# A change to a kernel

A Trainium2 kernel in Tile. Each change is traced through the code before it is run; then its result is given, and at the end why.

## The inputs

From the reference program:

~~~python
D_MODEL = 1024
BATCH = 1
SEQ = 1024
DEPTH = 1
DEC_BATCH = 8
DEC_SEQ = 8
PAST_LEN = 8192
PAGE_SIZE = 128
D_MIX = D_MODEL
D_A = D_MIX // 2
A_HEADS = 8
A_HEAD_DIM = D_A // A_HEADS
CHUNK = 128
D_B = D_MIX // 4
CONV_B = 31
D_C = D_MIX - D_A - D_B
CONV_C = 3
D_IN = 2 * D_A + 2 * D_B + 3 * D_C
D_FF = 4 * D_MODEL
EPS = 1e-6
kernel_name = "hybrid_chunkmlp_conformerconv_shortconv_step"
_first_inputs = setup_inputs
_narrow_inputs = setup_inputs
~~~

The reference program's inputs, by name, type and shape:

~~~text
x_prompt: float32 [1, 1024, 1024]
x_sample: float32 [8, 8, 1024]
state_conv_b: float32 [1, 8, 30, 256]
state_conv_c: float32 [1, 8, 2, 256]
norm1_g: float32 [1, 1024]
w_in: float32 [1, 1024, 2304]
a_ln_g: float32 [1, 512]
a_ln_b: float32 [1, 512]
a_ws: float32 [1, 8, 128, 128]
a_bias: float32 [1, 8, 128]
b_conv_w: float32 [1, 31, 256]
b_conv_b: float32 [1, 256]
b_ln_g: float32 [1, 256]
b_ln_b: float32 [1, 256]
c_conv_w: float32 [1, 3, 256]
w_out: float32 [1, 1024, 1024]
norm2_g: float32 [1, 1024]
w_ff1: float32 [1, 1024, 4096]
w_ff2: float32 [1, 4096, 1024]
norm_f_g: float32 [1024]
~~~

## The kernel

This version passes the check below. Parts that the changes do not touch are left out, as marked.

~~~python
from collections import deque
from contextlib import ExitStack
import concourse.bass as bass
import concourse.tile as tile
from concourse import mybir
from concourse._compat import with_exitstack
F32 = mybir.dt.float32
F32R = mybir.dt.float32r
AF = mybir.ActivationFunctionType
ALU = mybir.AluOpType
AX = mybir.AxisListType
P = 128
NT = 1088
NPR = 1024
CH = [(0, 384), (384, 384), (768, 320)]
KT = 8
CM = 384
EPS = 1e-6
RATE = 2.4
SEQ = list(range(26))
H = 272
G2 = 2 * H
PAD = 4
NCB = 30
NCC = 2
NSEQ = 8
TS = 8
GW = NCB + NPR + NSEQ * (NCB + TS)
XW = NCC + NPR + NSEQ * (NCC + TS)
C_G1, C_G2, C_GF, C_CB, C_LG, C_LB, C_WB, C_WC, C_AB = 0, 8, 16, 24, 26, 28, 30, 92, 98
NPAR = 102
@with_exitstack
def tile_trunk_step(ctx: ExitStack, tc: tile.TileContext, x, w, par, wst, wss, abias, lng, lnb, stb, stc,
                    y, nbp, ncp, nbs, ncs, nvs):
    nc = tc.nc
    pool = ctx.enter_context(tc.tile_pool(name="main", bufs=1))
    ring = ctx.enter_context(tc.tile_pool(name="ring", bufs=2))
    scr = ctx.enter_context(tc.tile_pool(name="scr", bufs=3))
    first = ctx.enter_context(ExitStack())
    psum = first.enter_context(tc.tile_pool(name="psum", bufs=8, space=bass.MemoryType.PSUM))
    dram = ctx.enter_context(tc.tile_pool(name="dram", bufs=1, space=bass.MemoryType.DRAM))
    ctx.enter_context(tc.manual_schedule())
    act, dve, gp, pe, sp = nc.scalar, nc.vector, nc.gpsimd, nc.tensor, nc.sync
    cnt = [0]
    def nm(s):
        cnt[0] += 1
        return f"{s}_{cnt[0]}"
    pairs = []
    def pair(i):
        return pairs[0].tile([P, 1024], F32, tag=f"pp{i % 4}", name=nm("pp"))
    turn = [0]
    at_bank = []
    def new_pair():
        turn[0] += 1
        return pair(turn[0])
    def bank():
        if pairs:
            return (pair(at_bank.pop(0)) if at_bank else new_pair())[:, :512]
        return psum.tile([P, 512], F32, tag="mm", name=nm("mm"))
    def scratch(dt=F32, n=CM):
        return scr.tile([P, CM], dt, tag="scr", name=nm("scr"))[:, :n]
    def f(ap):
        return ap.bitcast(F32)
    xr_dram = x.rearrange("(k p) t -> p k t", p=P)
    y_dram = y.rearrange("(k p) t -> p k t", p=P)
    parT = pool.tile([P, NPAR], F32, tag="par", name="parT")
    sp.dma_start(out=parT, in_=par)
    pexp = pool.tile([P, 13], F32, tag="pexp", name="pexp")
    means = pool.tile([P, 2], F32R, tag="means", name="means")
    mean1k = means[:, 0:1].to_broadcast([P, P])
    mean1k_f, mean256_f = (f(means[:, i:i + 1]).to_broadcast([P, P]) for i in range(2))
    rcmp = pool.tile([P, 34], F32, tag="rcmp", name="rcmp")
    rcol = pool.tile([P, 9], F32, tag="rcol", name="rcol")
    def pc(c, i):
        return parT[:, c + i:c + i + 1]
    def halves(a, hi, lo, lo_eng):
        act.activation(out=hi, in_=a, func=AF.Copy)
        lo_eng.tensor_tensor(out=lo, in0=a, in1=f(hi), op=ALU.subtract)
        return hi, lo
    def mean_rows(col, parts):
        n = parts[0].shape[1]
        st = bank()[:, :n]
        for i, a in enumerate(parts):
            pe.matmul(st, col, a, start=i == 0, stop=i == len(parts) - 1)
        return st
    def rstd_half(col, parts, tok, temp=scratch, how=None):
        n = tok[1]
        st = mean_rows(col, parts)
        sc = temp(F32, n)
        dve.transpose(out=sc, in_=st)
        return (how or rstd_pow)(tok, sc)
    def rstd_newton(tok, sc):
        t0, n = tok
        v = sc.rearrange("p (b j) -> p j b", j=32)
        m, r = v[:, 1], v[:, 2]
        y0 = rcmp[:, t0 // 32:(t0 + n) // 32]
        dve.tensor_scalar(out=m, in0=v[:, 0], scalar1=EPS, scalar2=None, op0=ALU.add)
        act.activation(out=r, in_=m, func=AF.Sqrt)
        dve.reciprocal(out=y0, in_=r)
        dve.tensor_tensor(out=r, in0=y0, in1=y0, op=ALU.mult)
        dve.scalar_tensor_tensor(out=r, in0=r, scalar=-0.5, in1=m, op0=ALU.mult, op1=ALU.mult)
        dve.scalar_tensor_tensor(out=y0, in0=r, scalar=1.5, in1=y0, op0=ALU.add, op1=ALU.mult)
    def rstd_pow(tok, sc):
        t0, n = tok
        b0, nb = t0 // 32, n // 32
        rc = rcmp[:, b0:b0 + nb]
        gp.tensor_scalar(out=rc, in0=sc[:, :n].rearrange("p (b j) -> p b j", j=32)[:, :, 0],
                         scalar1=EPS, scalar2=None, op0=ALU.add)
        gp.tensor_tensor(out=rc, in0=rc, in1=pexp[:, :nb], op=ALU.pow)
    def rstd_bcast(tok, out):
        t0, n = tok
        b0, nb = t0 // 32, n // 32
        dve.transpose(out=out.rearrange("p (b j) -> p b j", j=32),
                      in_=rcmp[:, b0:b0 + nb].unsqueeze(2).to_broadcast([P, nb, 32]))
    raws = {}
    wts = {}
    def load(i, tag="raw"):
        raws[i] = ring.tile([P, 1024], F32, tag=tag, name=nm("raw"))
        sp.dma_start(out=raws[i], in_=w[SEQ[i]])
    def split(i, lo_eng, hi_t=None, lo_t=None):
        raw = raws.pop(i)
        hi = ring.tile([P, 1024], F32R, tag="hi", name=nm("whi")) if hi_t is None else hi_t
        lo = ring.tile([P, 1024], F32R, tag="lo", name=nm("wlo")) if lo_t is None else lo_t
        act.activation(out=hi, in_=raw, func=AF.Copy)
        lo_eng.tensor_tensor(out=lo, in0=raw, in1=f(hi), op=ALU.subtract)
        wts[i] = (hi, lo)
    def mm3(ps, a, b, first, last, chain=False):
        (ah, al), (bh, bl) = a, b
        pe.matmul(ps, ah, bh, start=first, stop=False, skip_group_check=chain)
        pe.matmul(ps, ah, bl, start=False, stop=False, skip_group_check=chain)
        pe.matmul(ps, al, bh, start=False, stop=last, skip_group_check=chain)
    def hl(t, s):
        return t[0][:, s], t[1][:, s]
    xh = [pool.tile([P, NT], F32R, tag=f"ah{k}", name=f"xh{k}") for k in range(KT)]
    xl = [pool.tile([P, NT], F32R, tag=f"al{k}", name=f"xl{k}") for k in range(KT)]
    mix = pool.tile([P, 4, NT], F32, tag="cm", name="mix")
    rb = pool.tile([P, NT], F32, tag="rb", name="rb")
    XR = KT * CM
    bufA = pool.tile([P, 4352], F32, tag="cn", name="bufA")
    bufB = pool.tile([P, 4352], F32, tag="yh", name="bufB")
    bufV = pool.tile([P, 4352], F32R, tag="yl", name="bufV")
    wsS = pool.tile([P, 1088], F32R, tag="v", name="wsS")
# ... lines 143 to 156 left out
    wvh = [pool.tile([P, 1024], F32R, tag=f"yth{i}", name=f"wvh{i}") for i in range(4)]
    wvl = [pool.tile([P, 1024], F32R, tag=f"ytl{i}", name=f"wvl{i}") for i in range(4)]
    def x_load(c, k0, k1):
        t0, n = CH[c]
        sp.dma_start(out=xraw[c][:, k0:k1, :n], in_=xr_dram[:, k0:k1, t0:t0 + n])
    def x_split(c, k):
        t0, n = CH[c]
        src = xraw[c][:, k, :n]
        act.activation(out=xh[k][:, t0:t0 + n], in_=src, func=AF.Copy, scale=pc(C_G1, k))
        dve.scalar_tensor_tensor(out=xl[k][:, t0:t0 + n], in0=src, scalar=pc(C_G1, k),
                                 in1=f(xh[k][:, t0:t0 + n]), op0=ALU.mult, op1=ALU.subtract)
    def x_sq(c, k):
        n = CH[c][1]
        act.activation(out=xraw[c][:, k:k + 2, :n], in_=xraw[c][:, k:k + 2, :n], func=AF.Square)
    def x_sum(c):
        t0, n = CH[c]
        v = xraw[c]
        if c < 2:
            dve.tensor_reduce(out=rb[:, t0:t0 + n], in_=v[:, :, :n].rearrange("p k t -> p t k"), op=ALU.add, axis=AX.X)
            return
        return [lambda a=a, o=o: gp.tensor_tensor(out=o, in0=v[:, 0:a, :n] if a > 1 else v[:, 0, :n],
                                                  in1=v[:, a:2 * a, :n] if a > 1 else v[:, 1, :n], op=ALU.add)
                for a, o in ((4, v[:, 0:4, :n]), (2, v[:, 0:2, :n]), (1, rb[:, t0:t0 + n]))]
    def x_half(c):
        t0, n = CH[c]
        xpart[c] = halves(rb[:, t0:t0 + n], scratch(F32R, n), scratch(F32R, n), dve if c else gp)
    def x_stats(c):
        xpow[c] = rstd_half(mean1k, xpart.pop(c), CH[c], how=lambda tok, sc: lambda: rstd_pow(tok, sc))
    xpart = {}
    xpow = {}
    def x_rcol(c):
        t0 = CH[c][0]
        xpow.pop(c)()
        i0, b0 = 3 * c, t0 // 32
        for q in range(4):
            ps = slice(32 * q, 32 * q + 32)
            if c < 2:
                gp.tensor_copy(out=rcol[ps, i0:i0 + 3], in_=rcmp[ps, b0 + q:b0 + q + 9:4])
            else:
                gp.tensor_copy(out=rcol[ps, i0:i0 + 2], in_=rcmp[ps, b0 + q:b0 + q + 5:4])
                gp.tensor_copy(out=rcol[ps, i0 + 2:i0 + 3], in_=rcmp[ps, 30 + q:31 + q])
    VB = [0, 128, 256, 384, 512, 640, 768, 896, 960]
    vps = {}
    def v_mm(i, k):
        if i not in vps:
            vps[i] = bank()
        b = VB[i]
        s = slice(512 * (k % 2), 512 * (k % 2) + 512)
        mm3(vps[i], (xh[k][:, b:b + P], xl[k][:, b:b + P]), (wvh[k // 2][:, s], wvl[k // 2][:, s]),
            k == 0, k == KT - 1)
    def v_tile(i, mid=None, at=6):
        for k in range(KT):
            if k == at and mid:
                mid()
            v_mm(i, k)
    def v_gelu(i):
        r = i % 2
        vt, t = v32[r], bst[:, r]
        act.activation(out=vt, in_=vps.pop(i), func=AF.Gelu_apprx_tanh, scale=rcol[:, i:i + 1])
        dve.bn_stats(out=t[:, 0:6], in_=vt)
        dve.bn_aggr(out=t[:, 6:8], in_=t[:, 0:6])
        gp.tensor_scalar(out=t[:, 1:2], in0=t[:, 7:8], scalar1=EPS, scalar2=None, op0=ALU.add)
        gp.tensor_tensor(out=t[:, 1:2], in0=t[:, 1:2], in1=pexp[:, 0:1], op=ALU.pow)
        dve.scalar_tensor_tensor(out=vt, in0=vt, scalar=t[:, 6:7], in1=lngT, op0=ALU.subtract, op1=ALU.mult)
    def v_split(i):
        r = i % 2
        vt, t = v32[r], bst[:, r]
        act.activation(out=vh[r], in_=vt, func=AF.Copy, scale=t[:, 1:2])
        dve.scalar_tensor_tensor(out=vl[r], in0=vt, scalar=t[:, 1:2], in1=f(vh[r]), op0=ALU.mult, op1=ALU.subtract)
        if i == 8:
            dve.scalar_tensor_tensor(out=vt[64:128], in0=vt[64:128], scalar=t[64:128, 1:2], in1=lnbT[64:128],
                                     op0=ALU.mult, op1=ALU.add)
            sp.dma_start(out=nvs, in_=vt[64:128, :])
    def v_mix(i):
        r = i % 2
# ... lines 232 to 262 left out
    for kp in range(4):
        if kp == 0:
            raws[0] = ring.tile([P, 1024], F32, tag="raw", name="wv0")
            for k in range(2):
                sp.dma_start(out=raws[0][:, 512 * k:512 * k + 512], in_=w[0, :, 512 * k:512 * k + 512])
                x_load(0, k, k + 1)
        else:
# ... lines 270 to 273 left out
    wsr = ring.tile([P, 1024], F32, tag="raw", name="wsr")
    sp.dma_start(out=wsr, in_=wst)
    wsr2 = ring.tile([P, 1024], F32, tag="raw", name="wsr2")
    sp.dma_start(out=wsr2[64:128, :512], in_=wss)
    sp.dma_start(out=lngT, in_=lng.partition_broadcast(P))
    raw = raws.pop(0)
    for k in range(2):
        s = slice(512 * k, 512 * k + 512)
        dve.tensor_copy(out=wvh[0][:, s], in_=raw[:, s])
        (dve if k else gp).tensor_tensor(out=wvl[0][:, s], in0=raw[:, s], in1=f(wvh[0][:, s]), op=ALU.subtract)
# ... lines 284 to 318 left out
    for h in range(2):
        sp.dma_start(out=abT[64 * h:64 * h + 64], in_=abias[h].partition_broadcast(64))
    sp.dma_start(out=lnbT[64:128], in_=lnb.partition_broadcast(64))
    wv3 = wsr.rearrange("p (h t) -> p h t", h=8)
    gp.affine_select(out=wv3, in_=wv3, pattern=[[0, 8], [1, P]], channel_multiplier=-1, base=0,
                     compare_op=ALU.is_ge, fill=0.0)
    ws3 = wsr2[64:128, :512].rearrange("p (h t) -> p h t", h=8)
    gp.affine_select(out=ws3, in_=ws3, pattern=[[0, 8], [1, 64]], channel_multiplier=-1, base=0,
                     compare_op=ALU.is_ge, fill=0.0)
    act.activation(out=bufV[:, 2048:3072], in_=wsr, func=AF.Copy)
    gp.tensor_tensor(out=bufV[:, 3072:4096], in0=wsr, in1=f(bufV[:, 2048:3072]), op=ALU.subtract)
# ... lines 330 to 333 left out
    gp.tensor_tensor(out=wsS[64:128, 512:1024], in0=wsr2[64:128, :512], in1=f(wsS[64:128, 0:512]), op=ALU.subtract)
# ... lines 335 to 344 left out
        ps = bank()
# ... lines 346 to 381 left out
    for c in range(3):
        rstd_bcast(CH[c], rb[:, CH[c][0]:sum(CH[c])])
    bg = deque()
    credit = [0.0]
    def pop(n):
        credit[0] += n
        while credit[0] >= 1:
            credit[0] -= 1
            if bg:
                bg.popleft()()
            if bgs:
                bgs.popleft()()
    nxt = [4]
    lo_of = [gp]
    def ahead(j):
        if j + 1 < len(SEQ):
            split(j + 1, lo_of[0])
        if j + 3 < len(SEQ):
            load(j + 3)
    def job(body, now=True):
        j = nxt[0]
        nxt[0] += 1
        if now:
            ahead(j)
        body(wts.pop(j))
    def wsl(wt, k):
        return hl(wt, slice(P * k, P * k + P))
    def xs(c, k):
        t0, n = CH[c]
        return xh[k][:, t0:t0 + n], xl[k][:, t0:t0 + n]
    def in_job(evac, extra=None, npop=0):
        def body(wt):
            for c in range(3):
                t0, n = CH[c]
                ps = bank()
                for k in range(KT):
                    mm3(ps[:, :n], wsl(wt, k), xs(c, k), k == 0, k == KT - 1)
                if extra:
                    extra(c)
                evac(c, ps[:, :n], slice(t0, t0 + n), n)
                pop(npop)
        job(body)
    late = [lambda: (v_gelu(7), v_split(6), v_mix(5)), lambda: (v_gelu(8), v_split(7), v_mix(6)),
            lambda: (v_split(8), v_mix(7))]
    glu = gbuf = None
    accs = [None, None]
    stmp = []
    bgs = deque()
    def g_sl(ft, c):
        t0, n = CH[c]
        m = min(n, NPR - t0)
        out = [(slice(0, m), glu[:, ft, NCB + t0:NCB + t0 + m])]
        if t0 + n > NPR:
            out.append((slice(m, n), glu[:, ft, NCB + NPR:].rearrange("p (n t) -> p n t", n=NSEQ)[:, :, NCB:]))
        return out
    def x_sl(cx, ft, c):
        t0, n = CH[c]
        m = min(n, NPR - t0)
        out = [(slice(0, m), cx[:, ft, NCC + t0:NCC + t0 + m])]
        if t0 + n > NPR:
            out.append((slice(m, n), cx[:, ft, NCC + NPR:].rearrange("p (n t) -> p n t", n=NSEQ)[:, :, NCC:]))
        return out
    def shaped(ap, dst):
        return ap if len(dst.shape) == 2 else ap.rearrange("p (n t) -> p n t", n=NSEQ)
# ... lines 446 to 449 left out
        def tap(j):
            w, src, d = pc(C_WB, 31 * ft + j), glu[:, ft, j:j + NPR], dst[:, :NPR]
            if j:
                dve.scalar_tensor_tensor(out=d, in0=src, scalar=w, in1=d, op0=ALU.mult, op1=ALU.add)
            else:
                dve.tensor_scalar(out=d, in0=src, scalar1=w, scalar2=pc(C_CB, ft), op0=ALU.mult, op1=ALU.add)
        def tap_s(j):
            w, src = pc(C_WB, 31 * ft + j), smp[:, :, j:j + TS]
            if j:
                t = stmp[j % 4].rearrange("p (n t) -> p n t", n=NSEQ)
                act.activation(out=t, in_=src, func=AF.Copy, scale=w)
                gp.tensor_tensor(out=sd, in0=sd, in1=t, op=ALU.add)
            else:
                act.activation(out=sd, in_=src, func=AF.Identity, scale=w, bias=pc(C_CB, ft))
# ... lines 464 to 466 left out
    def make_glu():
        nonlocal glu, gbuf
        gbuf = pool.tile([P, 2 * GW + NT + 256], F32, tag="cn", name="gbuf")
        glu = gbuf[:, :2 * GW].rearrange("p (f t) -> p f t", f=2)
        accs[0] = gbuf[:, 2 * GW:2 * GW + NT]
        stmp.extend(gbuf[:, 2 * GW + NT + 64 * i:2 * GW + NT + 64 * i + 64] for i in range(4))
        stbd = stb.rearrange("(f p) n t -> p f n t", p=P)
        for ft in range(2):
            gp.memset(glu[:, ft, 0:NCB], 0.0)
            sp.dma_start(out=glu[:, ft, NCB + NPR:].rearrange("p (n t) -> p n t", n=NSEQ)[:, :, :NCB], in_=stbd[:, ft])
    def g_evac(ft):
        def ev(c, ps, s, n):
            sc = scratch()
            dve.tensor_tensor(out=sc[:, :n], in0=ps, in1=rb[:, s], op=ALU.mult)
            act.activation(out=sc[:, :n], in_=sc[:, :n], func=AF.Sigmoid)
            for m, d in g_sl(ft, c):
                gp.tensor_tensor(out=d, in0=shaped(sc[:, m], d), in1=shaped(rb[:, s][:, m], d), op=ALU.mult)
        return ev
    def a_evac(ft):
        def ev(c, ps, s, n):
            for m, d in g_sl(ft, c):
                dve.tensor_tensor(out=d, in0=shaped(ps[:, m], d), in1=d, op=ALU.mult)
        return ev
    ya = [None, None]
    yb = [None, None]
    yc = [None, None]
    def u_evac(ut):
        def ev(c, ps, s, n):
            sc = scratch()
            dve.tensor_tensor(out=sc[:, :n], in0=ps, in1=rb[:, s], op=ALU.mult)
            act.activation(out=sc[:, :n], in_=sc[:, :n], func=AF.Gelu_apprx_tanh)
            gp.tensor_tensor(out=sc[:, :n], in0=sc[:, :n], in1=mix[:, ut, s], op=ALU.mult)
            act.activation(out=ya[0][:, ut, s], in_=sc[:, :n], func=AF.Copy)
            gp.tensor_tensor(out=ya[1][:, ut, s], in0=sc[:, :n], in1=f(ya[0][:, ut, s]), op=ALU.subtract)
        return ev
    def g0_body(wt):
        done = []
        for c in range(3):
            t0, n = CH[c]
            ps = bank()
            for k in range(KT):
                mm3(ps[:, :n], wsl(wt, k), xs(c, k), k == 0, k == KT - 1)
            late[c]()
            done.append((c, ps[:, :n], slice(t0, t0 + n), n))
        make_glu()
        for a in done:
            g_evac(0)(*a)
    job(g0_body)
    in_job(a_evac(0), extra=lambda c: v_mix(8) if c == 0 else None)
    conv31(0)
    in_job(g_evac(1), npop=RATE)
    in_job(a_evac(1), npop=RATE)
    accs[1] = pool.tile([P, NT], F32, tag="v", name="acc1")
# ... lines 520 to 524 left out
    def tails(buf, hist, seq, smp):
        sp.dma_start(out=seq, in_=buf[:, :, NPR:NPR + hist])
        for ft in range(2):
            sp.dma_start(out=smp[:, ft],
                         in_=buf[:, ft, hist + NPR:].rearrange("p (n t) -> p n t", n=NSEQ)[:, :, TS:TS + hist])
    ya[0] = pool.tile([P, 4, NT], F32R, tag="yh", name="yah")
    ya[1] = pool.tile([P, 4, NT], F32R, tag="yl", name="yal")
# ... lines 532 to 535 left out
    CX = 2 * XW
    cbuf = pool.tile([P, CX + NT], F32, tag="cm", name="cbuf")
    cx = cbuf[:, :CX].rearrange("p (f t) -> p f t", f=2)
    c3 = [cbuf[:, CX:CX + NT], None]
    lnm, lnq = gbuf[:, 0:CM], gbuf[:, CM:2 * CM]
    stcd = stc.rearrange("(f p) n t -> p f n t", p=P)
    for ft in range(2):
        gp.memset(cx[:, ft, 0:NCC], 0.0)
        sp.dma_start(out=cx[:, ft, NCC + NPR:].rearrange("p (n t) -> p n t", n=NSEQ)[:, :, :NCC], in_=stcd[:, ft])
    yc[0] = [pool.tile([P, NT], F32R, tag=f"yth{2 + i}", name=f"ych{i}") for i in range(2)]
    yc[1] = [pool.tile([P, NT], F32R, tag=f"ytl{2 + i}", name=f"ycl{i}") for i in range(2)]
    def c_evac(ft):
        def ev(c, ps, s, n):
            sc = scratch()
            dve.tensor_tensor(out=sc[:, :n], in0=ps, in1=rb[:, s], op=ALU.mult)
            for m, d in x_sl(cx, ft, c):
                gp.tensor_tensor(out=d, in0=shaped(sc[:, m], d), in1=shaped(rb[:, s][:, m], d), op=ALU.mult)
        return ev
# ... lines 554 to 568 left out
    def b_evac(ft):
        def ev(c, ps, s, n):
            sc = scratch()
            gp.tensor_tensor(out=c3[0][:, s], in0=c3[0][:, s], in1=rb[:, s], op=ALU.mult)
            dve.tensor_tensor(out=sc[:, :n], in0=ps, in1=c3[0][:, s], op=ALU.mult)
            act.activation(out=yc[0][ft][:, s], in_=sc[:, :n], func=AF.Copy)
            (dve if ft else gp).tensor_tensor(out=yc[1][ft][:, s], in0=sc[:, :n], in1=f(yc[0][ft][:, s]), op=ALU.subtract)
        return ev
    yb[0] = [pool.tile([P, NT], F32R, tag=f"yth{i}", name=f"ybh{i}") for i in range(2)]
    yb[1] = [pool.tile([P, NT], F32R, tag=f"ytl{i}", name=f"ybl{i}") for i in range(2)]
    def ln_steps(c):
        t0, n = CH[c]
        s = slice(t0, t0 + n)
        def a():
            gp.tensor_tensor(out=lnm[:, :n], in0=accs[0][:, s], in1=accs[1][:, s], op=ALU.add)
        def b():
            st = mean_rows(mean256_f, [lnm[:, :n]])
            q = [lnq[:, :n], scratch(F32, n)]
            for ft in range(2):
                dve.tensor_tensor(out=accs[ft][:, s], in0=accs[ft][:, s], in1=st, op=ALU.subtract)
                act.activation(out=q[ft], in_=accs[ft][:, s], func=AF.Square)
            dve.tensor_tensor(out=q[0], in0=q[0], in1=q[1], op=ALU.add)
        def d():
            rstd_half(mean256_f, [lnq[:, :n]], CH[c])
        def e():
            bc = scratch()
            rstd_bcast(CH[c], bc[:, :n])
            for ft in range(2):
                dve.tensor_tensor(out=accs[ft][:, s], in0=accs[ft][:, s], in1=bc[:, :n], op=ALU.mult)
                act.activation(out=accs[ft][:, s], in_=accs[ft][:, s], func=AF.Silu, scale=pc(C_LG, ft),
                               bias=pc(C_LB, ft))
        def g():
            for ft in range(2):
                act.activation(out=yb[0][ft][:, s], in_=accs[ft][:, s], func=AF.Copy)
                dve.tensor_tensor(out=yb[1][ft][:, s], in0=accs[ft][:, s], in1=f(yb[0][ft][:, s]), op=ALU.subtract)
# ... lines 604 to 607 left out
    def ln_slot():
        if ln_slots:
            for i, c in ln_slots.pop(0):
                ln[c][i]()
    for ft in range(2):
        if ft:
            lo_of[0] = dve
            pop(len(bg) + 1)
            credit[0] = 0.0
            bg.extend([lambda: None] * PAD + [ln_slot] * 10)
        rate = 1 if ft else RATE
        in_job(c_evac(ft), npop=rate)
# ... lines 620 to 625 left out
    wo2 = [pool.tile([P, NT], F32R, tag=f"a{m}7", name=f"wo2{m}")[:, :1024] for m in "hl"]
    rb2 = pool.tile([P, NT], F32, tag="rb", name="rb2")
    first.close()
    pairs.append(ctx.enter_context(tc.tile_pool(name="pairs", bufs=1, space=bass.MemoryType.PSUM)))
    x2d = dram.tile([KT, P, NT], F32, tag="x2d", name="x2d")
    x2 = []
    def x2_load(tag):
        x2.append(pool.tile([P, 4, NT], F32, tag=tag, name=f"x2_{tag}"))
        x2_fill(len(x2) - 1, 0)
    def x2_fill(i, g):
        for k in range(4):
            a = (4 * i + k) * P
            sp.dma_start(out=x2[i][:, k, gs(g)], in_=x[a:a + P, gs(g)])
    def gs(g):
        return slice(G2 * g, G2 * g + G2)
    def both(ps, gr=(0, 1)):
        return ps.rearrange("p (g t) -> p g t", g=2)[:, gr[0]:gr[-1] + 1, :H]
    def halfs(a, gr=(0, 1)):
        return a.rearrange("p (g t) -> p g t", g=2)[:, gr[0]:gr[-1] + 1]
    OC = ((0, 288), (288, 256))
    def out_part(ps, wt, g, ks, first, last, cs=(0, 1)):
        for c in cs:
            o, n = OC[c]
            for k in ks:
                mm3(ps[:, 224 + o:224 + o + n], wsl(wt, k), hl(ysrc[k], slice(G2 * g + o, G2 * g + o + n)),
                    first and k == ks[0], last and k == ks[-1])
    def out_evac(fo, g, ps, first, cut=(0, G2)):
        o, n = cut
        s = slice(G2 * g + o, G2 * g + o + n)
        xx = x2[fo // 4][:, fo % 4, s]
        dve.tensor_tensor(out=xx, in0=ps[:, 224 + o:224 + o + n], in1=xx, op=ALU.add)
        sc = rb2[:, s] if first else (vv[0][:, G2 + o:G2 + o + n] if g else rb2[:, G2 + o:G2 + o + n])
        act.activation(out=sc, in_=xx, func=AF.Square)
        sp.dma_start(out=x2d[fo, :, s], in_=xx)
        if first:
            return lambda: None
        return lambda: dve.tensor_tensor(out=rb2[:, s], in0=rb2[:, s], in1=sc, op=ALU.add)
    npart = {}
    def norm_half(g, cut=(0, G2)):
        s = slice(G2 * g + cut[0], G2 * g + cut[0] + cut[1])
        npart[g, cut] = halves(rb2[:, s], ya[0][:, 0, s], ya[0][:, 1, s], dve)
    def stat_mm(parts, ps, cut, col=mean1k):
        for o, n in OC:
            if cut[0] <= o < cut[0] + cut[1]:
                for i, a in enumerate(parts):
                    pe.matmul(ps[:, 224 + o:224 + o + n], col, a[:, o - cut[0]:o - cut[0] + n],
                              start=i == 0, stop=i == len(parts) - 1)
    def stat_rest(g, ps, buf, cut):
        o, n = cut
        sc = buf[:, G2 * g + o:G2 * g + o + n]
        dve.transpose(out=sc, in_=ps[:, 224 + o:224 + o + n])
        rstd_newton((G2 * g + o, n), sc)
        rstd_bcast((G2 * g + o, n), sc)
    def norm_stat(g, ps, buf, cut=(0, G2)):
        stat_mm(npart[g, cut], ps, cut)
        stat_rest(g, ps, buf, cut)
    xops = [[], []]
    def xop(g, s):
        return xops[g][s]
    def y_slots():
        yt = [pool.tile([P, 4 * NT], F32R, tag=t, name=f"xb_{t}") for t in ("yh", "yl")]
        xops[1] += [(yt[i][:, o:o + NT], yt[i][:, o + NT:o + 2 * NT]) for i in range(2) for o in (0, 2 * NT)]
        xops[1] += [tuple(pool.tile([P, NT], F32R, tag=f"yt{m}{i}", name=f"xb{m}{i}") for m in "hl") for i in range(3)]
    def quart(a):
        return a.rearrange("p (k t) -> p k t", k=4)
    def xq(g, kh, th):
        t0 = G2 * g + H * th
        return x2[kh][:, :, t0:t0 + H]
    def x_norm(g, ks, c):
        a = slice(G2 * g + OC[c][0], G2 * g + OC[c][0] + OC[c][1])
        for k in ks:
            xx = x2[k // 4][:, k % 4, a]
            dve.scalar_tensor_tensor(out=xx, in0=xx, scalar=pc(C_G2, k), in1=rb2[:, a], op0=ALU.mult, op1=ALU.mult)
    XAT = [(0, 0), (1, 0), (1, 1), (0, 0), (0, 1), (1, 1), (1, 0)]
    def x_hi(g, s):
        act.activation(out=quart(xop(g, s)[0]), in_=xq(g, *XAT[s]), func=AF.Copy)
    def x_lo(g, s):
        hi, lo = xop(g, s)
        dve.tensor_tensor(out=quart(lo), in0=xq(g, *XAT[s]), in1=quart(f(hi)), op=ALU.subtract)
    def x_comb(g, out, a, b):
        dve.tensor_tensor(out=xq(g, *out), in0=xq(g, *a), in1=xq(g, *b), op=ALU.subtract)
# ... lines 707 to 725 left out
    wod = dram.tile([6, 2, P, 1024], F32, tag="wod", name="wod")
    wob = {}
    def out_keep(fo, wt):
        wob[fo] = wt
        for i in range(2):
            if fo < 6:
                sp.dma_start(out=wod[fo, i], in_=f(wt[i]))
    def out_fetch(fo, tags=None):
        wob[fo] = [ring.tile([P, 1024], F32R, tag=t, name=nm("wob")) for t in tags] if tags else wo2
        for i in range(2):
            sp.dma_start(out=f(wob[fo][i]), in_=wod[fo, i])
    w1d = dram.tile([7, P, 1024], F32, tag="w1d", name="w1d")
    w1raw = [pool.tile([P, NT], F32, tag=f"a{m}0", name=f"w1raw{m}")[:, :1024] for m in "hl"]
    w1tmp = pool.tile([P, NT], F32, tag="ah1", name="w1tmp")[:, :512]
    w1op = [pool.tile([P, NT], F32R, tag=t, name=f"w1op_{t}")[:, :1024] for t in ("al1", "ah2", "al2", "ah3", "al3", "ah4", "al4")]
    def w_load(j, raws_):
        for i in range(2):
            sp.dma_start(out=raws_[i], in_=w[26 + 2 * j + i])
    def w_sums(s, raws_, s2):
        a11, a12, a21, a22 = raws_[0][:, :512], raws_[0][:, 512:], raws_[1][:, :512], raws_[1][:, 512:]
        if s == 2:
            dve.tensor_tensor(out=a21, in0=a11, in1=a21, op=ALU.subtract)
            dve.tensor_tensor(out=s2, in0=a22, in1=a21, op=ALU.subtract)
        if s == 3:
            dve.tensor_tensor(out=a11, in0=s2, in1=a11, op=ALU.add)
            dve.tensor_tensor(out=a12, in0=a12, in1=s2, op=ALU.subtract)
    def w_parts(s, raws_, s2, op):
        a11, a12, a21, a22 = raws_[0][:, :512], raws_[0][:, 512:], raws_[1][:, :512], raws_[1][:, 512:]
        hi, lo = op[:, :512], op[:, 512:]
        src = [a11, a12, s2, a11, a21, a12, a22][s]
        act.activation(out=hi, in_=src, func=AF.Copy)
        dve.tensor_tensor(out=lo, in0=src, in1=f(hi), op=ALU.subtract)
    def w_prep(s, raws_, s2, op):
        w_sums(s, raws_, s2)
        w_parts(s, raws_, s2, op)
    def w1_prep(s):
        w_prep(s, w1raw, w1tmp, w1op[s])
        sp.dma_start(out=w1d[s], in_=f(w1op[s]))
    at_bank.extend((0, 3, 0))
    def out_first(wt):
        ps = new_pair()
        out_keep(len(held), wt)
        out_part(ps, wt, 0, [0, 1, 2, 3, 6, 7], True, False)
        if not held:
            split(nxt[0] + 1, dve, *wo2)
            load(nxt[0] + 3)
        held.append((wt, ps))
        pop((2, 1, 0)[len(held) - 1])
# ... lines 774 to 793 left out
    job(out_first, now=False)
    for i, (wt, ps) in enumerate(held):
        out_part(ps, wt, 0, [4, 5], False, True)
        if i == 0:
# ... lines 798 to 803 left out
    for fo, extra in zip(range(3, KT), ((), (0, 1), (2,), (3, 4), (5, 6))):
        job(out_job(fo, extra))
    vv.append(pool.tile([P, NT], F32, tag="v", name="vv"))
    todo = deque()
    xops[0] += [tuple(pool.tile([P, NT], F32R, tag=f"a{m}{i}", name=f"xa{m}{i}") for m in "hl") for i in range(7)]
    todo.extend(x_ops(0))
    def some(n):
        for _ in range(n):
            if todo:
                todo.popleft()()
    gd = [dram.tile([7, P, G2], F32, tag=f"gd{p}", name=f"gd{p}") for p in range(16)]
    grd = [dram.tile([7, 2, P, G2], F32, tag=f"gr{p}", name=f"gr{p}") for p in range(16)]
    SPLIT = (0, 3, 4, 5)
    wraw = [None, None]
    wslot = list(wo2)
    stemp = [None]
    UNITS = 32
    def unit_load(u):
        w_load(u, wraw[u % 2])
    def wop(u, s):
        v = wslot[s] if u < UNITS - 1 else last_slot(s)
        return v[:, :512], v[:, 512:]
    def prep(u, s):
        w_prep(s, wraw[u % 2], stemp[0], wslot[s] if u < UNITS - 1 else last_slot(s))
        if s == 6 and u + 2 < UNITS:
            unit_load(u + 2)
    ST = [0, 2, 4, 6, 8, 10, 12, 14, 1, 3, 5, 9, 11, 13, 15]
    stn = [13, 0]
    owner = {}
    def x2_slot(i):
        return x2[i // 8].rearrange("p k t -> p (k t)")[:, G2 * (i % 8):G2 * (i % 8) + G2]
    def stage_slot(u, key):
        n = stn[0 if u else 1]
        stn[0 if u else 1] += 1
        i = n % 15 if u else n // 2
        for h in (0, 1) if u else (n % 2,):
            assert owner.get((i, h), "") in done, (key, owner[i, h])
            owner[i, h] = key
        t = x2_slot(ST[i])
        return t if u else t[:, H * (n % 2):H * (n % 2) + H]
    done = {""}
    banks = {}
    stg = {}
    def ps_of(u, name):
        if (u, name) not in banks:
            banks[u, name] = pair(3 * u + "abcd".index(name))
        return banks[u, name]
    def chain(u, s, gr):
        return ("d", True) if (u, s, gr) == (0, 5, (1,)) else (CHAIN[s], OPENS[s])
    CHAIN = ["a", "c", "a", "b", "a", "b", "a"]
    OPENS = [True, True, False, True, False, False, False]
    def ff1_mm(u, s, gr):
        hi, lo = wop(u, s)
        name, opens = chain(u, s, gr)
        ps = ps_of(u, name)
        for g in gr:
            xh_, xl_ = xop(g, s)
            for k in range(4):
                c, t = slice(128 * k, 128 * k + 128), slice(H * k, H * k + H)
                mm3(ps[:, 512 * g:512 * g + H], (hi[:, c], lo[:, c]), (xh_[:, t], xl_[:, t]),
                    opens and k == 0, k == 3, not opens)
    def ff1_out(u, s, gr):
        ps = both(ps_of(u, chain(u, s, gr)[0]), gr)
        def slot(name, last=False):
            key = (u, name) if u else (u, name, gr[0])
            if key not in stg:
                stg[key] = stage_slot(u, key)
            if last:
                done.add(key)
            t = stg[key]
            return (t, halfs(t, gr)) if u else (t, t.rearrange("p (g t) -> p g t", g=1))
        def spill(name, d, last=False):
            t = slot(name, last)[0]
            sp.dma_start(out=d[:, H * gr[0]:H * gr[-1] + H], in_=t[:, H * gr[0]:H * gr[-1] + H] if u else t)
        def copy(name, func=AF.Copy):
            act.activation(out=slot(name)[1], in_=ps, func=func)
        def square(name, add, last=True):
            c = slot(name)[1]
            dve.tensor_tensor(out=c, in0=c if u == 0 else ps, in1=slot(add, last)[1], op=ALU.add)
            dve.scalar_tensor_tensor(out=c, in0=c, scalar=0.0, in1=c, op0=ALU.max, op1=ALU.mult)
        def part_hi(name, i):
            act.activation(out=slot(name + "h")[1].bitcast(F32R), in_=slot(name)[1], func=AF.Copy)
            spill(name + "h", grd[u][i, 0])
        def part_lo(name, i):
            c = slot(name)[1]
            dve.tensor_tensor(out=c.bitcast(F32R), in0=c, in1=slot(name + "h", True)[1], op=ALU.subtract)
            spill(name, grd[u][i, 1], True)
        def sub(out, a, b):
            dve.tensor_tensor(out=slot(out)[1], in0=slot(a)[1], in1=slot(b)[1], op=ALU.subtract)
        def combine():
            sub("t1", "g12", "g11")
            part_hi("t1", 3)
            sub("g12", "g22", "g12")
            part_hi("g12", 4)
            sub("t2", "g22", "t1")
            spill("t2", gd[u][2])
        def fourth():
            c = slot("g21")[1]
            dve.tensor_tensor(out=c, in0=c, in1=c, op=ALU.mult)
            spill("g21", gd[u][1])
            t4 = "u2" if u else "p5"
            sub(t4, "g21", "t2")
            spill(t4, gd[u][6], True)
            slot("g21", True)
            slot("t2", True)
        def twelve():
            if gr[0]:
                c = slot("p5")[1]
                dve.tensor_tensor(out=c, in0=c, in1=slot("p3")[1], op=ALU.add)
            square("g12", "p5", False)
        los = [lambda: part_lo("g11", 0), lambda: part_lo("g22", 5), lambda: part_lo("t1", 3), lambda: part_lo("g12", 4)]
        if u == 0:
            copy({0: "p0", 1: "g11", 3: "p3", 5: "p5", 2: "g12", 4: "g22", 6: "g21"}[s], AF.Relu if s == 6 else AF.Copy)
            if s == 6:
                later.extend([lambda: (square("g11", "p0"), part_hi("g11", 0)), twelve,
                              lambda: (square("g22", "p3"), part_hi("g22", 5)), combine, fourth] + los)
        elif s == 0:
            copy("p0")
        elif s == 1:
            square("g11", "p0")
            part_hi("g11", 0)
        elif s == 2:
            copy("u2")
        elif s == 3:
            copy("p3")
        elif s == 4:
            square("g22", "p3")
            part_hi("g22", 5)
        elif s == 5:
            square("g12", "u2", False)
            combine()
        else:
            copy("g21", AF.Relu)
            fourth()
            los[0]()
            at(now[0] + 1, lambda: (los[1](), los[2]()))
            at(now[0] + 2, los[3])
    later = deque()
    GS = []
    def g_slots():
        GS.extend(xops[1][:2])
        for i in range(2, 7):
            GS.extend((xops[0][i], xops[1][i]))
    def gop(b, s):
        return GS[(7 * b + s) % 12]
    def last_slot(s):
        return GS[(8, 8, 9, 9, 10, 10, 11)[s]][(0, 1, 0, 1, 0, 1, 0)[s]][:, :1024]
    def g_load(b, s):
        hi, lo = gop(b, s)
        for i in range(2):
            t = slice(G2 * i, G2 * i + G2)
            if s in SPLIT:
                sp.dma_start(out=f(hi)[:, t], in_=grd[2 * b + i][s, 0])
                sp.dma_start(out=f(lo)[:, t], in_=grd[2 * b + i][s, 1])
            else:
                sp.dma_start(out=f(lo)[:, t], in_=gd[2 * b + i][s])
    def g_split(b, s):
        if s not in SPLIT:
            hi, lo = gop(b, s)
            act.activation(out=hi, in_=f(lo), func=AF.Copy)
            dve.tensor_tensor(out=lo, in0=f(lo), in1=f(hi), op=ALU.subtract)
    acc0 = []
    def acc_new():
        acc0.extend(pool.tile([P, NT], F32, tag=t, name=f"acc_{t}") for t in ("ah0", "al0", "ah1", "al1"))
    def acc(fo):
        return acc0[fo] if fo < 4 else x2[1][:, fo - 4]
    TAGS = {"a": 0, "c": 2, "b": 2}
    def ps2(u, q, name, g0):
        key = (u, q, name, g0)
        if key not in banks:
            i = q if g0 and name == "b" else (2 * (u % 2) + TAGS[name] + q) % 4
            banks[key] = pair(i), i
        return banks[key][0]
    def ff2_mm(u, s, q, gr):
        b = (u - 16) // 2
        hi, lo = wop(u, s)
        gh, gl = gop(b, s)
        ps = ps2(u, q, CHAIN[s], gr[0] if len(gr) == 1 else 0)
        for g in gr:
            for i in range(2):
                c, t = slice(128 * (2 * i + q), 128 * (2 * i + q) + 128), slice(G2 * i + H * g, G2 * i + H * g + H)
                mm3(ps[:, 512 * g:512 * g + H], (hi[:, c], lo[:, c]), (gh[:, t], gl[:, t]), OPENS[s] and i == 0, i == 1, not OPENS[s])
    TO = [(0, 0), (0, 0), (0, 1), (1, 1), (1, 1), (0, 1), (1, 0)]
    NEW = [True, False, True, True, False, False, True]
    def ff2_out(u, s, q, gr):
        i, th = TO[s]
        ps = both(ps2(u, q, CHAIN[s], gr[0] if len(gr) == 1 else 0), gr)
        a = acc(2 * (u % 2) + q + 4 * i).rearrange("p (g h t) -> p h g t", g=2, h=2)[:, th, gr[0]:gr[-1] + 1]
        if u < 18 and NEW[s]:
            act.activation(out=a, in_=ps, func=AF.Copy)
        else:
            dve.tensor_tensor(out=a, in0=ps, in1=a, op=ALU.add)
    steps = [(0, s, (0,)) for s in range(7)] + [(0, s, (1,)) for s in (0, 1, 3, 5, 2, 4, 6)]
    steps += [(u, s, (0, 1)) for u in range(1, UNITS - 2) for s in range(7)]
    steps += [(u, s, (0,)) for u in (UNITS - 2, UNITS - 1) for s in range(7)]
    steps += [(u, s, (1,)) for u in (UNITS - 2, UNITS - 1) for s in (0, 1, 2, 4, 6)]
    steps += [(u, s, (1,)) for u in (UNITS - 2, UNITS - 1) for s in (3, 5)]
    first_use, last_use = {}, {}
    for i, (u, s, gr) in enumerate(steps):
        first_use.setdefault((u, s), i)
        last_use[u, s] = i
    beside = {}
    def at(i, job_):
        beside.setdefault(i, []).append(job_)
    LEAD = 6
    when = {}
    for u in range(UNITS):
        for s in range(7):
            if u == 0:
                i = -1
            elif u < UNITS - 1:
                i = max(last_use[u - 1, s] + 1, first_use[u, s] - LEAD, when[u - 1, 6])
            else:
                i = max(last_use[UNITS - 3, (2, 2, 3, 3, 4, 4, 5)[s]] + 1, first_use[u, 0] + (-10, -9, -8, -4, -3, -2, -1)[s])
            when[u, s] = max(i, when.get((u, s - 1), -1))
            if u == 1:
                at(last_use[0, s] + 1, lambda s=s: sp.dma_start(out=f(wslot[s]), in_=w1d[s]))
            elif u == UNITS - 1 and s == 3:
                at(when[u, s] - 1, lambda u=u, s=s: w_sums(s, wraw[u % 2], stemp[0]))
                at(when[u, s], lambda u=u, s=s: w_parts(s, wraw[u % 2], stemp[0], last_slot(s)))
            elif u:
                at(when[u, s], lambda u=u, s=s: prep(u, s))
    free = [0, 1, 2, 2, 3, 3, 4]
    for s in range(7):
        i = last_use[15, free[s]]
        at(i + 1, lambda s=s: g_load(0, s))
        at(i + 4, lambda s=s: g_split(0, s))
    for b in range(1, 8):
        i0 = first_use[14 + 2 * b, 0]
        for s in range(7):
            at(i0 + (1 + s if s < 5 else s + 4), lambda b=b, s=s: g_load(b, s))
            at(i0 + (5, 6, 8, 9, 11, 12, 14 if b < 7 else 15)[s], lambda b=b, s=s: g_split(b, s))
    for i in range(4):
        for u, fos in ((17, (0, 1, 4, 5)), (18, (2, 3, 6, 7))):
            at(first_use[u + 2 * i, 0] + 1, lambda fo=fos[i]: gp.dma_start(out=acc(fo), in_=x2d[fo], accum_op=ALU.add))
    fin = [None]
    tmps = [0]
    def tmp():
        tmps[0] += 1
        return x2_slot(tmps[0] % 8)
    def fin_sq(g, fo, cut=(0, G2)):
        s = slice(G2 * g + cut[0], G2 * g + cut[0] + cut[1])
        sc = fin[0][:, s] if fo == 0 else tmp()[:, :cut[1]]
        act.activation(out=sc, in_=acc(fo)[:, s], func=AF.Square)
        return sc
    def fin_add(g, fo, sc, cut=(0, G2)):
        s = slice(G2 * g + cut[0], G2 * g + cut[0] + cut[1])
        if fo:
            dve.tensor_tensor(out=fin[0][:, s], in0=fin[0][:, s], in1=sc, op=ALU.add)
    def fin_scale(g, fo, cut=(0, G2)):
        xx = acc(fo)[:, G2 * g + cut[0]:G2 * g + cut[0] + cut[1]]
        act.activation(out=xx, in_=xx, func=AF.Copy, scale=pc(C_GF, fo))
    def fin_half(g, cut=(0, G2)):
        s = slice(G2 * g + cut[0], G2 * g + cut[0] + cut[1])
        npart[g, cut] = halves(fin[0][:, s], *(v[:, s] for v in GS[0]), dve)
    def fin_out(g, fo, eng, q, cut=(0, G2)):
        s = slice(G2 * g + cut[0], G2 * g + cut[0] + cut[1])
        xx = acc(fo)[:, s]
        eng.tensor_tensor(out=xx, in0=xx, in1=fin[0][:, s], op=ALU.mult)
        q.dma_start(out=y_dram[:, fo, s], in_=xx)
    after = {}
    def then(i, job_):
        after.setdefault(i, []).append(job_)
    def fin_sqs(i, g, fos, cut=(0, G2), half=None):
        def sums():
            for fo, sc in zip(fos, scs):
                fin_add(g, fo, sc, cut)
            if half:
                fin_half(g, half)
        scs = []
        at(i, lambda: scs.extend(fin_sq(g, fo, cut) for fo in fos))
        at(i, lambda: [fin_scale(g, fo, cut) for fo in fos])
        then(i, sums)
    E = [first_use[UNITS - 1, 6] + 1, len(steps)]
    TH = [(0, H), (H, H)]
    CUT = [(0, 256), (256, 288)]
    for i, fos in [(-8, (0, 1)), (-7, (4, 5)), (-1, (2, 3)), (0, (6, 7))]:
        fin_sqs(E[0] + i, 0, fos, half=(0, G2) if i == 0 else None)
    for i, fos, t in [(2, (0, 1), 0), (5, (4, 5), 0), (7, (2, 3), 0), (10, (6, 7), 0), (11, (0, 1), 1), (12, (4, 5), 1)]:
        fin_sqs(E[0] + i + (t and fos[0] == 0), 1, fos, TH[t], half=CUT[0] if i == 10 else None)
    at(E[0] + 2, lambda: norm_stat(0, pair(banks[UNITS - 2, 0, "c", 1][1]), fin[0]))
    for fo in range(8):
        at(E[0] + 4 + fo, lambda fo=fo: fin_out(0, fo, gp, sp))
    def stat_tok(ps, parts, col, o=0, first=True, last=True):
        for i, a in enumerate(parts):
            pe.matmul(ps[:, o:o + a.shape[1]], col, a, start=first and i == 0, stop=last and i == len(parts) - 1)
    def stat_chain(g, ps, cut):
        t = (G2 * g + cut[0], cut[1])
        sc = fin[0][:, t[0]:t[0] + t[1]]
        dve.transpose(out=sc, in_=ps[:, :cut[1]])
        rstd_newton(t, sc)
        rstd_bcast(t, sc)
    def early():
        ps = pair(2)
        stat_tok(ps, npart[1, CUT[0]], mean1k)
        then(E[0] + 12, lambda: stat_chain(1, ps, CUT[0]))
        then(E[0] + 12, lambda: [fin_out(1, fo, gp, sp, CUT[0]) for fo in range(8)])
    at(E[0] + 12, early)
    last_sq = {}
    at(E[0] + 13, lambda: last_sq.update({fo: fin_sq(1, fo, TH[1]) for fo in (6, 7)}))
    at(E[0] + 13, lambda: [fin_scale(1, fo, TH[1]) for fo in (6, 7)])
    now = [0]
    def run(i):
        u, s, gr = steps[i]
        now[0] = i
        if u < 16:
            ff1_mm(u, s, gr)
        else:
            for q in range(2):
                ff2_mm(u, s, q, gr)
        for job_ in beside.pop(i, []):
            job_()
        if u < 16:
            ff1_out(u, s, gr)
        else:
            for q in range(2):
                ff2_out(u, s, q, gr)
        for job_ in after.pop(i, []):
            job_()
    def raw_first():
        wraw[0] = [ring.tile([P, 1024], F32, tag="raw", name=f"wraw{i}") for i in range(2)]
        unit_load(0)
    def slot_ring():
        wslot.append(ring.tile([P, 1024], F32R, tag="hi", name=nm("wsh")))
        wslot.append(ring.tile([P, 1024], F32R, tag="lo", name=nm("wsl")))
    rest = [lambda: out_fetch(1, ("hi", "lo")), lambda: out_fetch(2, ("hi", "lo")), raw_first,
            lambda: out_fetch(4, ("hi", "lo")), lambda: out_fetch(5, ("hi", "lo")), lambda: None, slot_ring]
    stemp[0] = vv[0][:, 0:512]
    norm_half(0)
    for i, fo in enumerate((6, 7, 0, 1, 2, 3, 4)):
        ps = new_pair()
        out_part(ps, wob[fo], 1, range(KT), True, True)
        if i == 0:
            norm_stat(0, new_pair(), rb2)
        if i == 6:
            some(len(todo))
            prep(0, 0)
            prep(0, 1)
            w_sums(2, wraw[0], stemp[0])
            w_sums(3, wraw[0], stemp[0])
        out_evac(fo, 1, ps, i == 0)()
        rest[i]()
        some(3)
    ps, st = [pair(2), pair(1)], pair(3)
    out_part(ps[0], wob[5], 1, range(KT), True, True, (0,))
    for s in (2, 3):
        w_parts(s, wraw[0], stemp[0], wslot[s])
    out_evac(5, 1, ps[0], False, OC[0])()
    norm_half(1, OC[0])
    out_part(ps[1], wob[5], 1, range(KT), True, True, (1,))
    stat_mm(npart[1, OC[0]], st, OC[0])
    add = out_evac(5, 1, ps[1], False, OC[1])
    stat_rest(1, st, rb2, OC[0])
    add()
    norm_half(1, OC[1])
    slot_ring()
    wslot.append(pool.tile([P, NT], F32R, tag="v", name="wsv")[:, :1024])
    y_slots()
    wraw[1] = [pool.tile([P, NT], F32, tag=f"yt{m}3", name=f"wrawo{m}")[:, :1024] for m in "hl"]
    g_slots()
    todo.extend(x_ops(1))
    prep(0, 4)
    for i in range(len(steps)):
        for _ in range({14: 5, 15: 4, 16: 3, 17: 3, 18: 3}.get(i, 0)):
            later.popleft()()
        if i == first_use[16, 0]:
            acc_new()
        if i == first_use[UNITS - 2, 0]:
            fin[0] = pool.tile([P, NT], F32, tag="rb", name="fin")
        run(i)
        if i == 0:
            prep(0, 5)
        elif i == 1:
            some(1)
            prep(0, 6)
            some(1)
            stat_mm(npart[1, OC[1]], st, OC[1])
            stat_rest(1, st, rb2, OC[1])
            stemp[0] = x2_slot(7)[:, :512]
            unit_load(3)
        else:
            some(2)
    ps = pair(3)
    o = G2 + CUT[1][0]
    stat_tok(ps, [fin[0][:, o:o + 288]], mean1k_f, last=False)
    for fo in (6, 7, 2, 3):
        sq = last_sq[fo] if fo in last_sq else fin_sq(1, fo, TH[1])
        stat_tok(ps, [sq], mean1k_f, 16, False, fo == 3)
    stat_chain(1, ps, CUT[1])
    for fo in (2, 3):
        fin_scale(1, fo, TH[1])
    for i, fo in enumerate((0, 1, 4, 5, 6, 7, 2, 3)):
        fin_out(1, fo, dve, act if i % 2 else sp, CUT[1])
_OUTS = [("y", (1024, NT)), ("nbp", (256, 30)), ("ncp", (256, 2)), ("nbs", (256, 8, 30)), ("ncs", (256, 8, 2)),
         ("nvs", (64, 512))]
def _layout(i):
    import numpy as np
    c = np.ascontiguousarray
    x = np.concatenate([i["x_prompt"].reshape(1024, 1024), i["x_sample"].reshape(64, 1024)], 0)
    w_in = i["w_in"][0]
    def cols(m):
        k, n = m.shape
        t = m.reshape(8, 128, n // 128, 128)
        return [t[:, :, j].transpose(1, 0, 2).reshape(128, 1024) for j in range(n // 128)]
    ws = []
    wv = w_in[:, 512:1024].reshape(4, 2, 128, 512)
    ws += [wv[j].transpose(1, 0, 2).reshape(128, 1024) for j in range(4)]
    u, a, g = cols(w_in[:, :512]), cols(w_in[:, 1024:1280]), cols(w_in[:, 1280:1536])
    b, cc, xx = cols(w_in[:, 1536:1792]), cols(w_in[:, 1792:2048]), cols(w_in[:, 2048:2304])
    ws += [g[0], a[0], g[1], a[1]] + u + [cc[0], xx[0], b[0], cc[1], xx[1], b[1]]
    ws += cols(i["w_out"][0])
    f1 = cols(i["w_ff1"][0])
    for j in range(16):
        ws += f1[2 * j:2 * j + 2]
    w2 = i["w_ff2"][0].reshape(8, 2, 2, 128, 2, 2, 2, 128)
    for b in range(8):
        for h in range(2):
            ws += [w2[b, :, :, :, o, h].transpose(2, 1, 0, 3, 4).reshape(128, 1024) for o in range(2)]
    def pp(v):
        return v.reshape(-1, 128).T
    par = [pp(i["norm1_g"][0]), pp(i["norm2_g"][0]), pp(i["norm_f_g"]), pp(i["b_conv_b"][0]), pp(i["b_ln_g"][0]),
           pp(i["b_ln_b"][0])]
    for m in (i["b_conv_w"][0], i["c_conv_w"][0]):
        par += [m[:, :128].T, m[:, 128:].T]
    par.append(pp(i["a_ln_b"][0]))
    a_ws = i["a_ws"][0]
    wss = np.zeros((8, 8, 8, 8, 8), np.float32)
    for n in range(8):
        wss[n, :, :, n] = a_ws[:, :8, :8].transpose(2, 0, 1)
    return {
        "x": c(x.T), "w": c(np.stack(ws)), "par": c(np.concatenate(par, 1)),
        "wst": c(a_ws.transpose(2, 0, 1).reshape(128, 1024)), "wss": c(wss.reshape(64, 512)),
        "abias": c(i["a_bias"][0].reshape(4, 2, 128).transpose(1, 0, 2)),
        "lng": c(i["a_ln_g"][0]), "lnb": c(i["a_ln_b"][0]),
        "stb": c(i["state_conv_b"][0].transpose(2, 0, 1)), "stc": c(i["state_conv_c"][0].transpose(2, 0, 1)),
    }
def _unlayout(r):
    y = r["y"].T
    return (y[:1024].reshape(1, 1024, 1024), y[1024:].reshape(8, 8, 1024), r["nbp"].T[None, None],
            r["ncp"].T[None, None], r["nbs"].transpose(1, 2, 0)[None], r["ncs"].transpose(1, 2, 0)[None],
            r["nvs"].reshape(1, 8, 8, 512))
def kernel(**inputs):
    import numpy as np
    import concourse.bacc as bacc
    from concourse.bass_utils import run_bass_kernel_spmd
    nc = bacc.Bacc("TRN2", target_bir_lowering=False, num_devices=1)
    arrays, args = {}, []
    for name, a in _layout({k: np.asarray(v) for k, v in inputs.items()}).items():
        arrays[f"in_{name}"] = a
        args.append(nc.dram_tensor(f"in_{name}", a.shape, mybir.dt.from_np(a.dtype), kind="ExternalInput").ap())
    for name, shape in _OUTS:
        args.append(nc.dram_tensor(f"out_{name}", shape, F32, kind="ExternalOutput").ap())
    with tile.TileContext(nc) as tc:
        tile_trunk_step(tc, *args)
    r = run_bass_kernel_spmd(nc, [arrays], core_ids=[0])
    return _unlayout({name: r.results[0][f"out_{name}"] for name, _ in _OUTS})
~~~

## The check

Each version is built for the chip and then run in the instruction-level simulator with its race detector on. The run must end, and the outputs must be finite and agree with the reference within bounds. A version can fail by a data race, a semaphore race, a deadlock, NaN or inf, wrong values, a read of memory that it has not written, or a refusal by the build. The simulator fills memory that was never written with NaN and refuses most reads of bytes that still belong to an earlier tile. Tile gives a tile its slot at its first write; tiles of one tag take their slots in the order in which the code first writes them, while other ready work may be reordered; a deadlock over slots is found when the kernel is built.

## Change 1, to the kernel above

~~~diff
--- before.py
+++ after.py
@@ -1079,8 +1079,8 @@
     CUT = [(0, 256), (256, 288)]
     for i, fos in [(-8, (0, 1)), (-7, (4, 5)), (-1, (2, 3)), (0, (6, 7))]:
         fin_sqs(E[0] + i, 0, fos, half=(0, G2) if i == 0 else None)
-    for i, fos, t in [(2, (0, 1), 0), (5, (4, 5), 0), (7, (2, 3), 0), (10, (6, 7), 0), (11, (0, 1), 1), (12, (4, 5), 1)]:
-        fin_sqs(E[0] + i + (t and fos[0] == 0), 1, fos, TH[t], half=CUT[0] if i == 10 else None)
+    for i, fos, t in [(2, (0, 1), 0), (5, (4, 5), 0), (7, (2, 3), 0), (10, (6, 7), 0), (11, (4, 5), 1), (12, (0, 1), 1)]:
+        fin_sqs(E[0] + i, 1, fos, TH[t])
     at(E[0] + 2, lambda: norm_stat(0, pair(banks[UNITS - 2, 0, "c", 1][1]), fin[0]))
     for fo in range(8):
         at(E[0] + 4 + fo, lambda fo=fo: fin_out(0, fo, gp, sp))
@@ -1095,10 +1095,19 @@
         rstd_bcast(t, sc)
     def early():
         ps = pair(2)
-        stat_tok(ps, npart[1, CUT[0]], mean1k)
-        then(E[0] + 12, lambda: stat_chain(1, ps, CUT[0]))
-        then(E[0] + 12, lambda: [fin_out(1, fo, gp, sp, CUT[0]) for fo in range(8)])
-    at(E[0] + 12, early)
+        t = (G2, CUT[0][1])
+        sc = fin[0][:, t[0]:t[0] + t[1]]
+        stat_tok(ps, [sc], mean1k_f)
+        def pow_():
+            dve.transpose(out=sc, in_=ps[:, :t[1]])
+            rstd_pow(t, sc)
+        def outs():
+            rstd_bcast(t, sc)
+            for i, fo in enumerate((2, 0, 1, 4, 3, 6, 5, 7)):
+                fin_out(1, fo, gp if i % 2 == 0 or i > 5 else dve, sp, CUT[0])
+        then(E[0] + 11, pow_)
+        then(E[0] + 13, outs)
+    at(E[0] + 11, early)
     last_sq = {}
     at(E[0] + 13, lambda: last_sq.update({fo: fin_sq(1, fo, TH[1]) for fo in (6, 7)}))
     at(E[0] + 13, lambda: [fin_scale(1, fo, TH[1]) for fo in (6, 7)])
~~~

### Trace

1. The diff, in order.
   - Hunk 1, loop line: the last two g=1 entries become `(11, (4, 5), 1), (12, (0, 1), 1)`. The call loses its `+ (t and fos[0] == 0)` shift and its `half=CUT[0]`. Touched: `fin[0]` columns of `TH[1]`, `tmp()` slots, `acc(fo)`, and (through the dropped half) `GS[0]`.
   - Hunk 2, `early`: moves from `E[0] + 12` to `E[0] + 11` and takes `pair(2)` (tag pp2). It multiplies fp32 `fin[0]` by `mean1k_f`, then `pow_` at `E[0] + 11` and `outs` at `E[0] + 13`. Touched: `rcmp`, `pexp`, gpsimd, and a new `fo` order over gp/dve with stores on sp.

2. Step indices. `E[0] = first_use[31, 6] + 1`, so the (1,) steps start at E0.
   - E0+0..4: u=30, s = 0,1,2,4,6. E0+5..9: u=31, the same s.
   - E0+10, E0+11: u=30, s = 3, 5. E0+12, E0+13: u=31, s = 3, 5.
   - E[1] = E0+14. All of E0+11, 12 and 13 are real steps, so every `at` and `then` there is popped.

3. Are the accumulators finished when squared? `run` issues matmuls, then `beside`, then `ff2_out`, then `after`. A job at E0+i therefore sees outputs of steps up to E0+i-1.
   - From `TO` with u=30 (fo = q + 4i): half 1 of fo 4,5 comes from s=3,4, the last at E0+10. Half 1 of fo 0,1 comes from s=2,5, the last at E0+11.
   - The new places are E0+11 for (4,5) and E0+12 for (0,1). Each is one step after its last output, so the `acc` reads are in order.

4. PSUM for `early`. Does pp2 still hold a live chain at E0+11?
   - For g0=1: u=30 a → pairs 0,1; c → 2,3. u=31 a → 2,3; c → 0,1. Chain b → `q`, pairs 0,1, for both units.
   - Pair 2 is last used by u=31 chain a at E0+9 (s=6), evacuated by that step's `ff2_out`. Steps E0+10..13 use only pairs 0 and 1.
   - The `norm_stat` tile at E0+2 on pair 2 was already followed by u=31's chain a at E0+5. The final `ps = pair(3)` is another tag. The new pair 2 tile has one group of 256 columns, read by one transpose; no later owner precedes that read.

5. What does `early` read? `stat_tok(ps, [sc], mean1k_f)` with t = (544, 256), that is `fin[0][:, 544:800]`.
   - Its writers: fo 0 Square at E0+2 into `TH[0]` (columns 544..816), then `fin_add` for 1; 4,5; 2,3; and 6,7 at `then(E0+10)`.
   - All eight squares are in before E0+11's beside jobs. Matmul operands are both fp32, as in the closing `stat_tok`.

6. `pow_` and `outs`.
   - `dve.transpose(out=sc, in_=ps[:, :256])` overwrites 544..800 after the matmul that read it, and Tile tracks that dependency.
   - `rstd_pow`: b0 = 17, nb = 8, so `rcmp[:, 17:25]` and `pexp[:, :8]` (13 wide) are in bounds. gpsimd reads `fin` in SBUF, not PSUM.
   - The later `stat_chain(1, ps, CUT[1])` starts at 800 and uses `rcmp` 25..34, disjoint.
   - `rstd_bcast` writes 544..800 before the eight `fin_out` calls; fo list 2,0,1,4,3,6,5,7 covers each once. `fin_scale` over `TH[0]` ran by E0+10. Legal operands on gp and dve.

7. The dropped half: `npart[1, CUT[0]]` was read only by the old `stat_tok`, now gone. No dangling key.

8. The order of the `TH[1]` sums. The question is who first writes `fin[0]` columns 816..1088.
   - `fin_sq`: `sc = fin[0][:, s] if fo == 0 else tmp()[:, :cut[1]]`. Only fo 0 writes the sum buffer outright.
   - `fin_add`: `if fo: dve.tensor_tensor(out=fin[0][:, s], in0=fin[0][:, s], in1=sc, op=ALU.add)`. Every other fo reads it first.
   - In the earlier version (0,1) carried the shift `11 + 1`, so both groups stood at E0+12. Square of fo 0 was issued in `beside`, ahead of all sums in `after`.

9. The same by hand after the change, s = 816..1088.
   - E0+11 beside: fo 4 and fo 5 are squared into two `tmp()` slots.
   - E0+11 after: `sums` calls `fin_add(1, 4, ...)`, DVE reading `fin[0][:, 816:1088]`.
   - E0+12 beside: fo 0 Square writes `fin[0][:, 816:1088]` outright, one step later.

10. Did anything else write those columns of `fin`?
   - `fin[0] = pool.tile([P, NT], F32, tag="rb", name="fin")` is created at `first_use[UNITS - 2, 0]`, a new tile in the slot that `rb2` held.
   - The g=0 jobs write 0..544: fo 0 Square, adds, and `norm_stat(0, ..., fin[0])` with its transpose and broadcast.
   - The g=1 `TH[0]` jobs write 544..816. `pow_` writes 544..800 and comes after this sum in the `after` list anyway.
   - No line writes 816..1088 under the name `fin` before E0+11. The bytes there are `rb2`'s, an earlier tile in the slot.

11. Could dependency tracking move the fo 0 Square ahead? The schedule is manual, and the Square is traced after the add, so the overlap makes it wait for the add rather than precede it. It also needs the `acc` result of step E0+11. The read stays first.

12. If the stale read were let through, the Square at E0+12 would replace the column sums, dropping fo 4 and fo 5 from the mean in 816..1088. Wrong normalisation would follow there, but the stale read is met earlier.

13. Remaining place: at E0+13, fo 6,7 squares go to `tmp()` and are read by the closing matmuls. There `x2_slot(tmps % 8)` has the two new entries as its only neighbours, so the rotation is unharmed.

14. Weighing. Bank use, the fp32 statistics, the gpsimd pow and the output order all close. The swapped groups make `fin_add` for fo 4 read 272 columns of `fin` that this tile has never written and that still belong to `rb2`. This happens on every schedule and ahead of the value error in step 12. The forecast is a refused read of another tile's leftover bytes.

Verdict before the run: it reads memory that it has not written, or goes out of bounds (chance of passing: 3 in 100).

### Result

The version read memory that it had not written, or went out of bounds.

~~~text
RuntimeError: Attempt to read data for sbuf tensor fin_10339 (id: 233) accessed memory that's potentially conflicting with
  - rb2_2336 (line 627, id: 152)
~~~

## Trying a fix

Steps 8 to 10 of the trace found this fault. `fin_10339` is the tile `fin`, and `rb2_2336` is the earlier `rb2` of tag `rb`. The add for fo 4 reads columns 816 to 1088 at E0+11, a step before fo 0 fills them. Fo 4 must open that half.

~~~diff
--- before.py
+++ after.py
@@ -1044,10 +1044,10 @@
     def fin_sq(g, fo, cut=(0, G2)):
         s = slice(G2 * g + cut[0], G2 * g + cut[0] + cut[1])
-        sc = fin[0][:, s] if fo == 0 else tmp()[:, :cut[1]]
+        sc = fin[0][:, s] if fo == (4 if cut == TH[1] else 0) else tmp()[:, :cut[1]]
         act.activation(out=sc, in_=acc(fo)[:, s], func=AF.Square)
         return sc
     def fin_add(g, fo, sc, cut=(0, G2)):
         s = slice(G2 * g + cut[0], G2 * g + cut[0] + cut[1])
-        if fo:
+        if fo != (4 if cut == TH[1] else 0):
             dve.tensor_tensor(out=fin[0][:, s], in0=fin[0][:, s], in1=sc, op=ALU.add)
     def fin_scale(g, fo, cut=(0, G2)):
~~~

At E0+11 the Square of fo 4 writes columns 816 to 1088 before any add reads them; fo 5, 0 and 1 then come from `tmp()` and are each added once. `TH[0]` and g=0 still open with fo 0. The count of temporaries stays the same. The remaining risk lies in the new `early` path: pair 2, `rstd_pow` and the output order, which the failed run stopped short of proving. Bank ownership and the accumulator steps recount cleanly, so a pass is likely. Chance of passing: 90 in 100.

The patched version passed the check.

The run confirms the cure: no read of leftover bytes remains, and the outputs agree; a chip was not tried. It tested the two edits together, neither alone. No order is added and nothing of the change is given up. "Fo 4 must open that half" is too strict. With (4, 5) at E0+11, fo 5 could open it instead, if its plain write came before the add of fo 4. Placing (4, 5) at E0+12 beside (0, 1), with fo 0 as opener, would also serve, at the cost of that earlier place.

## Why change 1 failed

The deciding rule, that the simulator refuses most reads of bytes that still belong to an earlier tile, comes from the message and the stated check. Before the change, the `+ (t and fos[0] == 0)` shift kept both groups at one step, with fo 0's Square in `beside`, ahead of the sums in `after`.

A chip would be harmed too (not run): by the code, that Square, one step late, would overwrite the sums and lose fo 4 and 5.

The trace in hindsight. The forecast of the trace was right, and steps 8 to 10 decided it.

Step 13 is false where it says the rotation "has the two new entries as its only neighbours": the entries are reordered, not new, and 14 `tmp()` calls precede them. They take three slots (7, 0, 1), then fo 6 and 7 take 2 and 3, and the closing squares of fo 2 and 3 take 4 and 5, so the slots remain distinct. The patched version takes the same slots, the first three for fo 5, 0 and 1.

The refusal agrees with step 11, that the read stays ahead of the Square. It masked the value fault of step 12, which the patched version lacks.

To carry over. When accumulation groups are reordered, check which member initialises the sum buffer by a plain write, and that it still precedes every add into the same columns of that tile.
